# A change to a kernel

A Trainium2 kernel in Tile for eight cores. Each change is traced through the code before it is run; then its result is given, and at the end why.

## The inputs

From the reference program:

~~~python
D_MODEL = 1024
BATCH = 1
SEQ = 2048
DEPTH = 1
GRID_W = 64
CTX_LEN = 256
N_FOURIER_GROUPS = 4
FOURIER_GROUP_DIM = 128
FOURIER_WIDTH = N_FOURIER_GROUPS * FOURIER_GROUP_DIM
NA_HEADS = 8
HEAD_DIM = 64
NA_WIDTH = NA_HEADS * HEAD_DIM
IN_WIDTH = FOURIER_WIDTH + 3 * NA_WIDTH
WIN_ROWS = 8
WIN_COLS = 16
N_BRANCHES = 2
D_FF = 4 * D_MODEL
ROPE_THETA = 10000.0
NORM_EPS = 1e-6
N_MOD = 6
kernel_name = "hybrid_fourier_natten_dit_block"
_drawn_inputs = setup_float32
def setup_float32(seed: int = 0) -> dict:
    key = jax.random.key(0)
    ks = jax.random.split(key, 20)
    nrm = lambda k, shape, s: jax.random.normal(k, shape, jnp.float32) * s
    return {
        "x": nrm(ks[0], (BATCH, SEQ, D_MODEL), 1.0),
        "c": nrm(ks[1], (BATCH, D_MODEL), 1.0),
        "ctx": nrm(ks[2], (BATCH, CTX_LEN, D_MODEL), 1.0),
        "c_ctx": nrm(ks[3], (D_MODEL,), 1.0),
        "w_ada": nrm(ks[4], (DEPTH, D_MODEL, N_MOD * D_MODEL), D_MODEL ** -0.5),
        "b_ada": nrm(ks[5], (DEPTH, N_MOD * D_MODEL), 0.02),
        "norm1_g": 1.0 + nrm(ks[6], (DEPTH, D_MODEL), 0.02),
        "norm2_g": 1.0 + nrm(ks[7], (DEPTH, D_MODEL), 0.02),
        "w_in": nrm(ks[8], (DEPTH, D_MODEL, IN_WIDTH), D_MODEL ** -0.5),
        "q_norm_g": 1.0 + nrm(ks[9], (DEPTH, HEAD_DIM), 0.02),
        "k_norm_g": 1.0 + nrm(ks[10], (DEPTH, HEAD_DIM), 0.02),
        "rpb": nrm(ks[11], (DEPTH, NA_HEADS, 2 * WIN_ROWS - 1, 2 * WIN_COLS - 1), 0.1),
        "w_branch_gate": nrm(ks[12], (DEPTH, D_MODEL, N_BRANCHES * D_MODEL), D_MODEL ** -0.5),
        "w_fourier_out": nrm(ks[13], (DEPTH, FOURIER_WIDTH, D_MODEL), FOURIER_WIDTH ** -0.5),
        "w_attn_out": nrm(ks[14], (DEPTH, NA_WIDTH, D_MODEL), NA_WIDTH ** -0.5),
        "w_out": nrm(ks[15], (DEPTH, D_MODEL, D_MODEL), D_MODEL ** -0.5),
        "w_mlp1": nrm(ks[16], (DEPTH, D_MODEL, D_FF), D_MODEL ** -0.5),
        "w_mlp2": nrm(ks[17], (DEPTH, D_FF, D_MODEL), D_FF ** -0.5),
    }
def setup_float32(seed=0):
    import zlib
    import numpy as np
    out = dict(_drawn_inputs(seed))
    spreads = {}
    factors = {'norm1_g': 8.0, 'norm2_g': 3.38, 'q_norm_g': 8.0, 'k_norm_g': 8.0, 'rpb': 8.0}
    for name, (base, spread) in spreads.items():
        noise = np.random.default_rng([zlib.crc32(name.encode()), seed]).standard_normal(out[name].shape)
        drawn = base * np.exp(spread * noise) if base else spread * noise
        out[name] = __import__('jax').numpy.asarray(drawn.astype(out[name].dtype))
    for name, factor in factors.items():
        out[name] = (out[name] * factor).astype(out[name].dtype)
    return out
def setup_inputs():
    return {k: jnp.asarray(v).astype(jnp.bfloat16) for k, v in setup_float32(0).items()}
~~~

## The kernel

This version passes the check below. Parts that the changes do not touch are left out, as marked.

~~~python
import numpy as np
import concourse.bass as bass
from concourse import mybir
BF = mybir.dt.bfloat16
F16 = mybir.dt.float16
F32 = mybir.dt.float32
ALU = mybir.AluOpType
AF = mybir.ActivationFunctionType
KB = 1024
GROUPS = [list(range(8))]
ENGINES = {getattr(mybir.EngineType, e) for e in ("PE", "SP", "Pool", "DVE", "Activation")}
def input_shard_spec():
    eight = ("core_a", "core_b", "hbm")
    return {
        "ctx": (None, eight, None),
        "rpb": (None, eight, None, None),
    }
def _tables():
    p = np.arange(128)
    ident = np.eye(128, dtype=np.float16)
    block = (p[:, None] // 16 == p[None, :] // 16).astype(np.float16)
    d = np.arange(128)[:, None]
    rt = np.concatenate(
        [np.cos(2 * np.pi * d * np.arange(65)[None] / 128), np.sin(2 * np.pi * d * np.arange(1, 64)[None] / 128)], 1
    ) / 16.0
    ones = np.ones((128, 128), np.float16)
    q, key = p, np.arange(64)
    c = q % 64
    a = q // 64
    cs = np.clip(c - 8, 0, 48)
    col_ok = (key[None] >= cs[:, None]) & (key[None] < cs[:, None] + 16)
    colmask = np.where(col_ok, 0.0, -30000.0)
    rho = np.arange(9)
    row_ok = (rho[None] >= a[:, None]) & (rho[None] < a[:, None] + 8)
    inner = np.where(row_ok[:, :, None] & col_ok[:, None, :], 0.0, -30000.0).reshape(128, 576)
    consts = np.concatenate([ident, block, rt, ones], 1).astype(np.float16)
    masks = np.concatenate([colmask, inner], 1).astype(np.float16)
    loc = 2 * p[:, None] + np.arange(2)[None]
    n = (loc // 128 * 1024 + loc % 128)[:, None, :] + 128 * np.arange(8)[None, :, None]
    k = 128 * np.arange(8)[:, None] + np.arange(128)[None]
    ang = 2 * np.pi * ((n[None, :, :, :, None] * k[:, None, None, None, :]) % 2048) / 2048
    cs_t = (np.stack([np.cos(ang), np.sin(ang)], 4) / 32.0).reshape(8, 128, 4096).astype(np.float16)
    i = p % 16
    freq = 10000.0 ** (-(2.0 * i) / 32.0)
    rope = np.zeros((8, 128, 2, 68), np.float16)
    for r in range(8):
        ang = freq[:, None] * np.concatenate([2 * r + np.array([0, 1, 16, 17]), np.arange(64)])[None]
        rope[r, :, 0], rope[r, :, 1] = np.cos(ang), np.sin(ang)
    flip = np.zeros((128, 128), np.float16)
    flip[p, a * 64 + 63 - c] = 1.0
    return consts, masks, cs_t, rope, flip
def kernel(tc, ins, outs):
# ... lines 53 to 60 left out
    w_gate = ins["w_branch_gate"][0].rearrange("(k p) n -> p k n", p=128)
    w_fo = ins["w_fourier_out"][0].rearrange("(k p) n -> p k n", p=128)
    w_ao = ins["w_attn_out"][0].rearrange("(k p) n -> p k n", p=128)
    w_out = ins["w_out"][0].rearrange("(k p) n -> p k n", p=128)
    w_1 = ins["w_mlp1"][0].rearrange("(k p) n -> p k n", p=128)
    w_2 = ins["w_mlp2"][0].rearrange("(k p) n -> p k n", p=128)
    w_ada = ins["w_ada"][0].rearrange("(p k) n -> p k n", k=8)
    b_ada = ins["b_ada"]
    out = outs[0][0].rearrange("(t r p) n -> p r t n", r=8, t=2)
    with (
        tc.sbuf_pool(name="sb", bufs=1) as pool,
        tc.psum_pool(name="ps", bufs=1) as pp,
        tc.tile_pool(name="dr", bufs=1, space=bass.MemoryType.DRAM) as dpool,
        tc.manual_schedule(engines=ENGINES),
    ):
        cnt = [0]
        def S(name, shape, dt, off):
            cnt[0] += 1
            return pool.tile(shape, dt, name=f"{name}_{cnt[0]}", offset=int(off * KB))
        def mm(shape, dt=F32):
            return pp.tile(shape, dt, name="mm", tag="mm", bufs=3)
        def big(shape, dt=F32):
            return pp.tile(shape, dt, name="big", tag="big", bufs=2)
        def aux(shape, dt=F32):
            return pp.tile(shape, dt, name="aux", tag="aux", bufs=1)
        def after(inst, other, why):
            tc.add_manual_dep(
# ... lines 88 to 90 left out
        chain = []
        def load(dst, src, behind=None):
            d = nc.sync.dma_start(out=dst, in_=src)
            if behind is not None:
                after(d, behind, "the exchange goes first")
            elif len(chain) >= 2:
                after(d, chain[-2], "short DMA queue")
            chain.append(d)
            return d
        xt = S("xt", [128, 2, 1024], BF, 160)
        hxT = S("hxT", [128, 8, 288], F16, 164)
        qT = S("qT", [128, 8, 256], F16, 168.5)
        kT = S("kT", [128, 8, 288], F16, 172.5)
        vT = S("vT", [64, 8, 288], F16, 177)
        th = S("th", [128, 16, 256], F16, 181.5)
        cst = S("cst", [128, 512], F16, 189.5)
        ident, block, rtab, ones = (cst[:, 128 * i : 128 * i + 128] for i in range(4))
        msk = S("msk", [128, 640], F16, 190.5)
        colmask, inner = msk[:, 0:64], msk[:, 64:640]
        yrecv = S("yrecv", [128, 2, 8, 64], F16, 59)
        pall = S("pall", [128, 8, 2, 512], F16, 112)
        sm = 62.0
        ad1 = S("ad1", [128, 4], F32, sm)
        ad1all = S("ad1all", [128, 8, 2, 2], F32, sm + 0.125)
        ad2 = S("ad2", [128, 4], F32, sm + 0.25)
        ad2all = S("ad2all", [128, 4, 8], F32, sm + 0.375)
        sT = S("sT", [128, 8, 2], F16, sm + 0.5)
        gn = S("gn", [128, 64], F32, sm + 0.8125)
        gqk = S("gqk", [128, 16], F32, sm + 0.625)
        modA = S("modA", [128, 16], F32, sm + 0.6875)
        st = S("st", [128, 16], F32, sm + 0.75)
        cT = S("cT", [128, 2, 8], BF, sm + 1.125)
        cE = S("cE", [128, 2, 8], F32, sm + 1.1875)
        epsb = S("epsb", [128, 2], F32, sm + 1.25)
        nmx = S("nmx", [128, 16], F32, sm + 1.3125)
        rsum = S("rsum", [128, 32], F32, sm + 1.375)
        gn_r = S("gn_r", [64, 128], BF, sm + 1.5)
        gq_r = S("gq_r", [8, 16], BF, sm + 1.75)
        nc.scalar.dma_start(out=cT[:, 0], in_=ins["c"][0].rearrange("(p k) -> p k", k=8))
        nc.scalar.dma_start(out=cT[:, 1], in_=ins["c_ctx"].rearrange("(p k) -> p k", k=8))
        nc.scalar.preload_act_table_set("natural_log_exp_and_others")
        pid = nc.sync.partition_id()
        wad1 = S("wad1", [128, 8, 256], BF, 64)
        nc.sync.dma_start(out=xt[:, 0], in_=ins["x"][0][bass.ds(pid * 128, 128)])
        nc.sync.dma_start(out=wad1[:], in_=w_ada[:, :, bass.ds(pid * 256, 256)])
        nc.sync.dma_start(out=xt[:, 1], in_=ins["x"][0][bass.ds(pid * 128 + 1024, 128)])
        ct = S("ct", [32, 1024], BF, 128)
        rp = S("rp", [15, 128], BF, 56)
        rps = S("rps", [15, 31], BF, 56.25)
        nc.scalar.dma_start(out=ct[:], in_=ins["ctx"][0])
        nc.gpsimd.dma_start(out=gq_r[0:4], in_=ins["q_norm_g"][0].rearrange("(j i) -> j i", j=4))
# ... lines 142 to 149 left out
        chain.append(nc.sync.dma_start(out=win[2][:, 4:6], in_=w_in[:, 4:6, 1024:1536]))
# ... lines 151 to 153 left out
        warmed = [0]
        def warm(n):
            for _ in range(n):
                j = warmed[0] % 4
                nc.tensor.matmul(
                    pk[j // 2][:, j % 2], lhsT=zero[:, 0:128], rhs=zero[:], start=warmed[0] < 4, stop=False
                )
                warmed[0] += 1
        warm(12)
        nc.vector.memset(epsb[:, 0:1], 1e-6)
        nc.vector.memset(epsb[:, 1:2], 64e-6)
        with tc.collective(
            replica_groups=GROUPS,
            shared_outs=[ad1all[:], ad2all[:], kT[0:64], vT[:], qT[0:64], pall[:], yrecv[:]],
            sems=7,
        ) as cc:
            s_ad1, s_ad2, s_k, s_q, s_v, s_p, s_y = cc.sems
            nc.scalar.activation(out=cE[:], in_=cT[:], func=AF.Exp, scale=-1.0)
            nc.vector.tensor_scalar(out=cE[:], in0=cE[:], scalar1=1.0, scalar2=None, op0=ALU.add)
            nc.vector.reciprocal(out=cE[:], in_=cE[:])
            nc.vector.tensor_tensor(
                out=sT[:].rearrange("p k c -> p c k"), in0=cE[:], in1=cT[:], op=ALU.mult
            )
            sq = S("sq", [128, 1024], F16, 130)
            sqx = S("sqx", [128, 1024], F16, 136)
            xh = S("xh", [128, 2, 1024], F16, 132)
            ch = S("ch", [32, 1024], F16, 138)
            def rstd(c, pn, bias=None):
                o = st[0:pn, c : c + 1]
                bias = epsb[0:pn, 0:1] if bias is None else bias
                nc.scalar.activation(out=o, in_=o, func=AF.Ln, scale=1.0 / 1024, bias=bias)
                nc.scalar.activation(out=o, in_=o, func=AF.Exp, scale=-0.5)
            nc.vector.tensor_tensor_reduce(
                out=sqx[0:32], in0=ct[:], in1=ct[:], scale=1.0, scalar=0.0, op0=ALU.mult, op1=ALU.add,
                accum_out=st[0:32, 2:3],
            )
            nc.scalar.activation(out=sq[:], in_=xt[:, 0], func=AF.Square, accum_out=st[:, 0:1])
            rstd(0, 128)
            rstd(2, 32)
            nc.scalar.activation(out=sq[:, 0:512], in_=xt[:, 1, 512:1024], func=AF.Square, accum_out=st[:, 3:4])
            nc.scalar.activation(
                out=st[:, 3:4], in_=st[:, 3:4], func=AF.Identity, scale=1.0 / 1024, bias=epsb[:, 0:1]
            )
            grep = S("grep", [8, 8, 16], BF, 61)
            nc.vector.tensor_copy(grep[:], gq_r[:].unsqueeze(1).to_broadcast([8, 8, 16]))
            nc.vector.tensor_scalar(out=xh[:, 0], in0=xt[:, 0], scalar1=st[:, 0:1], scalar2=None, op0=ALU.mult)
            pa = aux([128, 4])
            for m in range(2):
                o = pa[:, 2 * m : 2 * m + 2]
                for k in range(8):
                    nc.tensor.matmul(
                        o, lhsT=wad1[:, k, 128 * m : 128 * m + 128], rhs=sT[:, k], start=k == 0, stop=k == 7
                    )
            ad1_ready = nc.vector.tensor_copy(ad1[:], pa[:])
            nc.vector.tensor_tensor_reduce(
                out=sqx[:, 0:512], in0=xt[:, 1, 0:512], in1=xt[:, 1, 0:512], scale=1.0, scalar=0.0, op0=ALU.mult,
                op1=ALU.add, accum_out=st[:, 1:2],
            )
            rstd(1, 128, st[:, 3:4])
            nc.vector.tensor_scalar(out=ch[:], in0=ct[:], scalar1=st[0:32, 2:3], scalar2=None, op0=ALU.mult)
            n = cc.remote_dma_broadcast_einops(
                ad1all[:].rearrange("p r m c -> p r (m c)"), ad1[:], remote_sem=s_ad1, repeat="R p f -> S p R f"
            )
            cc.wait_inc(s_ad1, n, acquire=[ad1all[:]])
            load(win[2][:, 6:8], w_in[:, 6:8, 1024:1536], behind=ad1_ready)
            chain.append(nc.sync.dma_start(out=win[2][:, 0:4], in_=w_in[:, 0:4, 1024:1536]))
            rope = S("rope", [128, 2, 68], F16, 157)
            nc.sync.dma_start(out=rope[:], in_=t_rope[bass.ds(pid, 1)][0])
            nc.gpsimd.dma_start(out=rps[:], in_=ins["rpb"][0, 0])
            load(win[1][:], w_in[:, :, 512:1024])
            load(win[3][:], w_in[:, :, 1536:2048])
            rpd = dpool.tile([15, 128], BF, name="rpd")
# ... lines 226 to 229 left out
            nc.sync.dma_start(out=rpd[:], in_=rp[:])
            load(win[0][:], w_in[:, :, 0:512])
            flip = S("flip", [128, 128], F16, 56.5)
            nc.sync.dma_start(out=flip[:], in_=t_flip[:, :])
            nc.sync.dma_start(out=msk[:], in_=t_masks[:, :])
            tbf = S("tbf", [128, 14, 64], BF, 57)
            for a in range(2):
                src = bass.AP(rpd[:].tensor, rpd[:].offset + (1 - a) * 128, [[1, 64], [128, 14], [1, 64]])
                nc.sync.dma_start(out=tbf[64 * a : 64 * a + 64], in_=src)
            wg = [S("wg", [128, 8, 512], BF, off) for off in (64, 72, 80, 88)]
            load(wg[0][:], w_gate[:, :, 0:512])
            pg = aux([128, 72])
# ... lines 242 to 246 left out
            wperm, tabs = {}, {}
            def permute(g, ks):
                for k in ks:
                    nc.vector.tensor_copy(
                        wperm[g][:, k].rearrange("p j h i -> p h j i"),
                        win[g][:, k].rearrange("p (h j i) -> p h j i", h=8, j=4),
                    )
            for g, off in ((2, 32), (1, 40)):
                wperm[g] = S("wperm", [128, 8, 4, 8, 16], BF, off)
            nc.vector.tensor_copy(gn[:], pg[:, 0:64])
            nc.vector.tensor_copy(gqk[:, 0:4], pg[:, 64:68])
            permute(2, (4,))
            nc.vector.tensor_scalar(out=xh[:, 1], in0=xt[:, 1], scalar1=st[:, 1:2], scalar2=None, op0=ALU.mult)
            permute(2, (5,))
            px = [mm([128, 4, 256], F16) for _ in range(2)]
            pc = mm([128, 8, 32], F16)
            for k in range(8):
                nc.tensor.transpose(pc[:, k], ch[:, 128 * k : 128 * k + 128], ident[0:32, 0:32])
            for t in range(2):
                for k in range(8):
                    nc.tensor.transpose(
                        px[k // 4][:, k % 4, 128 * t : 128 * t + 128], xh[:, t, 128 * k : 128 * k + 128], ident
                    )
            warm(2)
            shf = ad1all[:, 0:4].rearrange("p r m c -> p (r m) c")
            scl = ad1all[:, 4:8].rearrange("p r m c -> p (r m) c")
            adl = ad1all[:].rearrange("p r m c -> p (r m) c")
            nc.vector.tensor_tensor(
                out=adl, in0=adl, in1=gn[:, 16:32].unsqueeze(2).to_broadcast([128, 16, 2]), op=ALU.add
            )
            for c in range(2):
                nc.vector.scalar_tensor_tensor(
                    out=modA[:, 8 * c : 8 * c + 8], in0=scl[:, :, c], scalar=1.0, in1=gn[:, 0:8],
                    op0=ALU.add, op1=ALU.mult,
                )
            hc = S("hc", [128, 8, 32], F32, 140)
            def context(k0, k1):
                nc.vector.tensor_tensor(
                    out=hc[:, k0:k1], in0=pc[:, k0:k1],
                    in1=modA[:, 8 + k0 : 8 + k1].unsqueeze(2).to_broadcast([128, k1 - k0, 32]), op=ALU.mult
                )
                nc.vector.tensor_tensor(
                    out=hxT[:, k0:k1, 256:288], in0=hc[:, k0:k1],
                    in1=shf[:, k0:k1, 1:2].to_broadcast([128, k1 - k0, 32]), op=ALU.add
                )
            context(4, 8)
            permute(2, (6, 7))
            context(0, 4)
            for k in range(4):
                if k == 2:
                    nc.vector.tensor_scalar(out=gqk[:, 4:8], in0=pg[:, 68:72], scalar1=8.0, scalar2=None, op0=ALU.mult)
                    nc.vector.tensor_scalar(out=gqk[:, 8:16], in0=gqk[:, 0:8], scalar1=-1.0, scalar2=None, op0=ALU.mult)
                nc.vector.tensor_scalar(
# ... lines 300 to 309 left out
            def tables(w):
                T0 = S("T0", [128, 4, 256], F16, 48 + 4 * w)
                T1 = S("T1", [128, 4, 256], F16, 50 + 4 * w)
                for a in range(2):
                    for T, jj, src, neg in ((T0, 0, 0, 0), (T0, 1, 1, 1), (T1, 0, 1, 0), (T1, 1, 0, 0)):
                        j = 2 * a + jj
                        if a:
                            angle = rope[:, src, 4:68].unsqueeze(1).to_broadcast([128, 4, 64])
                        else:
                            angle = rope[:, src, 0:4].unsqueeze(2).to_broadcast([128, 4, 64])
                        o = T[:, j].rearrange("p (r c) -> p r c", r=4)
                        gain = gqk[:, 8 * neg + 4 * w + j : 8 * neg + 4 * w + j + 1]
                        if w:
                            nc.scalar.activation(out=o, in_=angle, func=AF.Copy, scale=gain)
                        else:
                            nc.gpsimd.tensor_scalar(out=o, in0=angle, scalar1=gain, scalar2=None, op0=ALU.mult)
                tabs[w] = (T0, T1)
            tables(1)
            tables(0)
            wad2 = S("wad2", [128, 8, 512], BF, 104)
            csb = S("csb", [128, 8, 2, 2, 128], F16, 96)
            vr = S("vr", [128, 4, 288], F16, 150)
            def project_v(j):
                ps = mm([128, 288])
                for k in range(8):
                    nc.tensor.matmul(
                        ps[:], lhsT=win[3][:, k].rearrange("p (q j) -> p j q", j=4)[:, j], rhs=hxT[:, k],
                        start=k == 0, stop=k == 7,
                    )
                nc.scalar.copy(vr[:, j], ps[:])
                if j == 3:
                    n = cc.remote_dma_broadcast_einops(vT[:], vr[:], remote_sem=s_v, rearrange=pat)
                    cc.wait_inc(s_v, n, acquire=[vT[:]])
                    load(wg[1][:], w_gate[:, :, 512:1024], behind=cc.last_trigger)
                    load(csb[:].rearrange("p a b c d -> p (a b c d)"), t_cs[bass.ds(pid, 1)][0])
# ... lines 345 to 370 left out
            def rotate(w, raw, sqk, nt):
# ... lines 372 to 395 left out
                if w:
                    n = cc.remote_dma_broadcast_einops(kT[0:64], rv, remote_sem=s_k, rearrange=pat)
                    cc.wait_inc(s_k, n, acquire=[kT[0:64]])
                else:
                    n = cc.remote_dma_broadcast_einops(qT[0:64], rv, remote_sem=s_q, rearrange=pat)
                    cc.wait_inc(s_q, n, acquire=[qT[0:64]])
            fT = S("fT", [128, 4, 256], F16, 152.5)
            def four(g):
# ... lines 404 to 410 left out
            def gate(m):
                ps = mm([128, 256])
                for k in range(8):
                    nc.tensor.matmul(
                        ps[:], lhsT=wg[m // 4][:, k, 128 * (m % 4) : 128 * (m % 4) + 128], rhs=hxT[:, k, 0:256],
                        start=k == 0, stop=k == 7,
                    )
                nc.scalar.activation(out=th[:, m], in_=ps[:], func=AF.Tanh, scale=0.5)
# ... lines 419 to 510 left out
            for t in range(2):
# ... lines 512 to 518 left out
                nc.vector.tensor_copy(pq[:, t, 260:512].rearrange("p (g l) -> p g l", g=4), ps[:, :, 65:128])
            n = cc.remote_dma_broadcast_einops(pall[:], pq[:], remote_sem=s_p, repeat="R p a f -> S p R a f")
            cc.wait_inc(s_p, n, acquire=[pall[:]])
            p_sent = cc.last_trigger
            load(wg[2][:], w_gate[:, :, 1024:1536], behind=p_sent)
            load(wad2[:], w_ada[:, :, bass.ds(pid * 512 + 2048, 512)])
            load(wg[3][:], w_gate[:, :, 1536:2048])
            fo = S("fo", [128, 4, 1024], BF, 128)
            load(fo[:], w_fo)
            ao = S("ao", [128, 4, 1024], BF, 136)
            load(ao[:], w_ao)
            wo = S("wo", [128, 8, 1024], BF, 144)
            for h in range(2):
                load(wo[:, :, 512 * h : 512 * h + 512], w_out[:, :, 512 * h : 512 * h + 512])
            def flip_p(t):
                edge, nk, b0 = geom(t)
                pr = live[t]
                pt = mm([128, 7, 128], F16)
                nu = 6 if edge else 7
                for u in range(nu):
                    nc.tensor.transpose(pt[:, u], pr[:, 128 * u : 128 * u + 128], ident)
                pT = S("pT", [128, 7, 128], F16, 19.5 + 1.75 * (t % 2))
                nc.vector.tensor_copy(pT[:, 0:nu], pt[:, 0:nu])
                live[t] = pT
# ... lines 543 to 569 left out
            def spread(t):
                ab = S("ab", [128, 512], F16, 34 + t)
                nc.gpsimd.tensor_tensor(
                    out=ab[:], in0=eo[0][:], in1=eo[1][:], op=ALU.subtract if t else ALU.add
                )
                A = ab[:, 0:260].rearrange("p (g l) -> p g l", g=4)
                B = ab[:, 260:512].rearrange("p (g l) -> p g l", g=4)
                yf = S("yf", [128, 4, 128], F16, 36 + t)
                nc.gpsimd.tensor_copy(yf[:, :, 0:65:64], A[:, :, 0:65:64])
                nc.gpsimd.tensor_tensor(out=yf[:, :, 1:64], in0=A[:, :, 1:64], in1=B, op=ALU.subtract)
                full = yf[:]
                rev = bass.AP(full.tensor, full.offset + 127, [full.ap[0], [128, 4], [-1, 63]])
                nc.gpsimd.tensor_tensor(out=rev, in0=A[:, :, 1:64], in1=B, op=ALU.add)
                return yf
            def flip_y(t, yf):
                pt = mm([128, 4, 128], F16)
                for g in range(4):
                    nc.tensor.transpose(pt[:, g], yf[:, g], ident)
                nc.scalar.copy(yfT[:, :, 128 * t : 128 * t + 128], pt[:])
            uf = S("uf", [128, 8, 256], F16, 40)
            def merge_f(m):
                ps = mm([128, 256])
                for k in range(4):
                    nc.tensor.matmul(
                        ps[:], lhsT=fo[:, k, 128 * m : 128 * m + 128], rhs=yfT[:, k], start=k == 0, stop=k == 3
                    )
                nc.vector.scalar_tensor_tensor(
                    out=uf[:, m], in0=th[:, m], scalar=1.0, in1=ps[:], op0=ALU.add, op1=ALU.mult
                )
            gb = S("gb", [128, 2, 1024], F32, 48)
            dg = [S("dg", [128, 8, 128], F16, 44 + 2 * w) for w in range(2)]
            def diagonal(w):
                col, f = ((0, 0.5), (3, 1.0))[w]
                for k in range(8):
                    nc.gpsimd.tensor_scalar(
                        out=dg[w][:, k], in0=ident, scalar1=ad2all[:, col, k : k + 1], scalar2=f, op0=ALU.mult,
                        op1=ALU.mult,
                    )
            def gains(w):
                for h in range(2):
                    ps = mm([128, 512])
                    nc.tensor.matmul(
                        ps[:], lhsT=ones, rhs=dg[w][:, 4 * h : 4 * h + 4].rearrange("p a b -> p (a b)"),
                        start=True, stop=True,
                    )
                    nc.scalar.copy(gb[:, w, 512 * h : 512 * h + 512], ps[:])
            mod2 = S("mod2", [128, 8], F32, 61.5)
            def finish_ada():
                a2 = ad2all[:].rearrange("p m k -> p (m k)")
                nc.vector.tensor_tensor(out=a2, in0=a2, in1=gn[:, 32:64], op=ALU.add)
                nc.vector.scalar_tensor_tensor(
                    out=mod2[:], in0=ad2all[:, 2], scalar=1.0, in1=gn[:, 8:16], op0=ALU.add, op1=ALU.mult
                )
            def ada2():
                pa = mm([128, 8])
                for m in range(4):
                    o = pa[:, 2 * m : 2 * m + 2]
                    for k in range(8):
                        nc.tensor.matmul(
                            o, lhsT=wad2[:, k, 128 * m : 128 * m + 128], rhs=sT[:, k], start=k == 0, stop=k == 7
                        )
                nc.vector.tensor_copy(ad2[:], pa[:].rearrange("p (m c) -> p m c", c=2)[:, :, 0])
                n = cc.remote_dma_broadcast_einops(
                    ad2all[:].rearrange("p m (h f) -> p (m h) f", h=2), ad2[:], remote_sem=s_ad2,
                    repeat="R p f -> S p R f",
                )
                cc.wait_inc(s_ad2, n, acquire=[ad2all[:]])
            fill = {t: [lambda t=t: gate(t + 2)] for t in range(14)}
            fill[14], fill[15] = [], []
            yfs = {}
            fill[5].append(lambda: seq(0))
            fill[6].append(lambda: seq(1))
            fill[7].append(ada2)
            fill[8].append(lambda: yfs.update({0: spread(0), 1: spread(1)}))
            fill[10].append(finish_ada)
            fill[11].append(lambda: diagonal(0))
            fill[11].append(lambda: flip_y(0, yfs[0]))
            fill[12] += [lambda: flip_y(1, yfs[1]), lambda: diagonal(1)]
            fill[14] += [lambda: merge_f(0), lambda: merge_f(1), lambda: flip_p(15)]
            fill[15] += [lambda: merge_f(2), lambda: gains(0)]
            for t in range(16):
                if t < 15:
                    flip_p(t)
                for f in fill[t]:
                    f()
                if t < 14:
# ... lines 656 to 659 left out
            )
            cc.wait_inc(s_y, n, acquire=[yrecv[:]])
            y_sent = cc.last_trigger
            w1, w2 = [], {}
            for g in range(8):
                w1.append(S("w1", [128, 8, 512], BF, (64, 72, 96, 112, 120, 80, 104, 88)[g]))
                load(w1[g][:], w_1[:, :, 512 * g : 512 * g + 512], behind=y_sent if g == 2 else None)
            nc.scalar.preload_act_table_set("natural_log_exp_and_others")
            for m in range(3, 6):
                merge_f(m)
            gains(1)
            yaT = S("yaT", [128, 4, 256], F16, 38)
            for t in range(2):
                pt = mm([128, 4, 128], F16)
                for g in range(4):
                    nc.tensor.transpose(
# ... lines 676 to 693 left out
        h2T = S("h2T", [128, 8, 256], F16, 164)
        aT = [S("aT", [128, 8, 256], BF, 128 + 4 * q) for q in range(4)]
        for g in range(8):
            h, q = g // 4, g % 4
            w2[g] = S("w2", [128, 8, 512], BF, (0, 8, 16, 24, 32, 40, 144, 152)[g])
            load(w2[g][:], w_2[:, 8 * q : 8 * q + 8, 512 * h : 512 * h + 512])
        def hidden(m, t0, t1):
            nt = t1 - t0
            ps = mm([128, nt])
            for k in range(8):
                nc.tensor.matmul(
                    ps[:], lhsT=w1[m // 4][:, k, 128 * (m % 4) : 128 * (m % 4) + 128], rhs=h2T[:, k, t0:t1],
                    start=k == 0, stop=k == 7,
                )
            rl = S("rl", [128, 256], BF, 186.5 + 0.5 * (m % 2))
            nc.scalar.activation(out=rl[:, 0:nt], in_=ps[:], func=AF.Relu)
            nc.vector.tensor_tensor(out=aT[m // 8][:, m % 8, t0:t1], in0=rl[:, 0:nt], in1=rl[:, 0:nt], op=ALU.mult)
        def wout(t, c0, c1, slot, first=None, square=True):
            ps = big([128, c1 - c0])
            for k in range(8):
# ... lines 714 to 721 left out
            if square:
                squares(t, c0, c1, slot)
        def squares(t, c0, c1, slot):
            nc.scalar.activation(
                out=S("sq2", [128, c1 - c0], F16, 176.5 + 2 * t + c0 / 512)[:], in_=x2[:, t, c0:c1], func=AF.Square,
                accum_out=st[:, 3 + slot : 4 + slot],
            )
        def partial(t):
            c = 3 + 3 * t
            p_ = st[:, c : c + 1]
            nc.vector.tensor_tensor(out=p_, in0=p_, in1=st[:, c + 1 : c + 2], op=ALU.add)
            nc.vector.tensor_scalar(out=p_, in0=p_, scalar1=1.0 / 1024, scalar2=1e-6, op0=ALU.mult, op1=ALU.add)
        def norm(t):
            c = 3 + 3 * t
            r_ = st[:, 10 + t : 11 + t]
            nc.scalar.activation(
                out=r_, in_=st[:, c + 2 : c + 3], func=AF.Ln, scale=1.0 / 1024, bias=st[:, c : c + 1]
            )
            nc.scalar.activation(out=r_, in_=r_, func=AF.Exp, scale=-0.5)
        xh2 = [S("xh2", [128, 1024], F16, 182.5 + 2 * t) for t in range(2)]
        def scaled(t):
            nc.vector.tensor_scalar(
                out=xh2[t][:], in0=x2[:, t], scalar1=st[:, 10 + t : 11 + t], scalar2=None, op0=ALU.mult
            )
        def flip_x(t):
            pt = [mm([128, 4, 128], F16) for _ in range(2)]
            for k in range(8):
                nc.tensor.transpose(pt[k // 4][:, k % 4], xh2[t][:, 128 * k : 128 * k + 128], ident)
            return pt
        def shift(t, pt, ks):
            for k in ks:
                out_ = h2T[:, k, 128 * t : 128 * t + 128]
                if k < 4:
                    nc.vector.tensor_scalar(
                        out=out_, in0=pt[0][:, k], scalar1=mod2[:, k : k + 1], scalar2=ad2all[:, 1, k : k + 1],
                        op0=ALU.mult, op1=ALU.add,
                    )
                else:
                    nc.scalar.activation(
                        out=out_, in_=pt[1][:, k - 4], func=AF.Identity, scale=mod2[:, k : k + 1],
                        bias=ad2all[:, 1, k : k + 1],
                    )
        def hidden_tok(t, g, between=None):
            ps = big([128, 512])
            for k in (4, 5, 0, 1, 6, 7, 2, 3):
                if k == 6 and between is not None:
                    between()
                nc.tensor.matmul(
                    ps[:], lhsT=h2T[:, k, 128 * t : 128 * t + 128], rhs=w1[g][:, k], start=k == 4, stop=k == 3
                )
            rt = S("rt", [128, 512], BF, 56 + g)
            nc.scalar.activation(out=rt[:], in_=ps[:], func=AF.Relu)
            at = S("at", [128, 512], BF, (187.5 if t else 58) + g)
            nc.vector.tensor_tensor(out=at[:], in0=rt[:], in1=rt[:], op=ALU.mult)
            toks[t, g] = at
        def flip_a(t):
            for g in range(2):
                pt = mm([128, 4, 128], BF)
                for u in range(4):
                    nc.tensor.transpose(pt[:, u], toks[t, g][:, 128 * u : 128 * u + 128], identb)
                nc.vector.tensor_copy(aT[0][:, 4 * g : 4 * g + 4, 128 * t : 128 * t + 128], pt[:])
# ... lines 783 to 792 left out
        pa = flip_x(0)
# ... lines 794 to 802 left out
        def second():
            pb = flip_x(1)
            shift(1, pb, (4, 0, 5, 1, 6, 2, 7, 3))
        hidden_tok(0, 1, second)
        hidden_tok(1, 0)
        flip_a(0)
        hidden_tok(1, 1)
        for m in range(8, 10):
            hidden(m, 0, 256)
        flip_a(1)
        for m in range(10, 32):
            hidden(m, 0, 256)
        pieces = [(h, c0, c0 + 256, t) for h in range(2) for c0 in (0, 256) for t in range(2)][:-1]
        pieces += [(1, 256, 384, 1), (1, 384, 512, 1)]
        orecv = [S("orecv", [128, 8, 256], BF, 64 + 4 * q) for q in range(8)]
        with tc.collective(replica_groups=GROUPS, shared_outs=[o[:] for o in orecv], sems=9) as cc:
            stores = {}
            order = {0: (), 1: (0,), 2: (1,), 3: (2,), 4: (3,), 5: (4, 5), 6: (), 7: (), 8: (6, 8)}
            for q, (h, c0, c1, t) in enumerate(pieces):
# ... lines 822 to 833 left out
                n = cc.remote_dma_broadcast_einops(got, ob[:], remote_sem=cc.sems[q], repeat="R p f -> S p R f")
                cc.wait_inc(cc.sems[q], n, acquire=[got])
                stores[q] = (t, slice(512 * h + c0 // 256 * 256, 512 * h + c0 // 256 * 256 + 256))
                for u in order[q]:
# ... lines 838 to 840 left out
~~~

## The check

Each version is built for the chip and then run in the instruction-level simulator with its race detector on. The run must end, and the outputs must be finite and agree with the reference within bounds. A version can fail by a data race, a semaphore race, a deadlock, NaN or inf, wrong values, a read of memory that it has not written, or a refusal by the build. The simulator fills memory that was never written with NaN and refuses most reads of bytes that still belong to an earlier tile. Tile gives a tile its slot at its first write; tiles of one tag take their slots in the order in which the code first writes them, while other ready work may be reordered; a deadlock over slots is found when the kernel is built.

## Change 1, to the kernel above

~~~diff
--- before.py
+++ after.py
@@ -14,6 +14,9 @@
     return {
         "ctx": (None, eight, None),
         "rpb": (None, eight, None, None),
+        "w_ada": (None, eight, None),
+        "c": (None, eight),
+        "c_ctx": (eight,),
     }
 def _tables():
     p = np.arange(128)
@@ -64,7 +67,7 @@
     w_out = ins["w_out"][0].rearrange("(k p) n -> p k n", p=128)
     w_1 = ins["w_mlp1"][0].rearrange("(k p) n -> p k n", p=128)
     w_2 = ins["w_mlp2"][0].rearrange("(k p) n -> p k n", p=128)
-    w_ada = ins["w_ada"][0].rearrange("(p k) n -> p k n", k=8)
+    w_ada = ins["w_ada"][0]
     b_ada = ins["b_ada"]
     out = outs[0][0].rearrange("(t r p) n -> p r t n", r=8, t=2)
     with (
@@ -110,29 +113,31 @@
         yrecv = S("yrecv", [128, 2, 8, 64], F16, 59)
         pall = S("pall", [128, 8, 2, 512], F16, 112)
         sm = 62.0
-        ad1 = S("ad1", [128, 4], F32, sm)
-        ad1all = S("ad1all", [128, 8, 2, 2], F32, sm + 0.125)
-        ad2 = S("ad2", [128, 4], F32, sm + 0.25)
+        ad1 = S("ad1", [128, 32], F32, sm)
+        ad1all = S("ad1all", [128, 16, 2], F32, sm + 0.125)
+        ad2 = S("ad2", [128, 32], F32, sm + 0.25)
         ad2all = S("ad2all", [128, 4, 8], F32, sm + 0.375)
-        sT = S("sT", [128, 8, 2], F16, sm + 0.5)
+        ad1in = S("ad1in", [128, 9, 32], F32, 76)
+        ad2in = S("ad2in", [128, 9, 32], F32, 57)
+        sT = S("sT", [128, 2], F16, sm + 0.5)
         gn = S("gn", [128, 64], F32, sm + 0.8125)
         gqk = S("gqk", [128, 16], F32, sm + 0.625)
         modA = S("modA", [128, 16], F32, sm + 0.6875)
         st = S("st", [128, 16], F32, sm + 0.75)
-        cT = S("cT", [128, 2, 8], BF, sm + 1.125)
-        cE = S("cE", [128, 2, 8], F32, sm + 1.1875)
+        cT = S("cT", [128, 2], BF, sm + 1.125)
+        cE = S("cE", [128, 2], F32, sm + 1.1875)
         epsb = S("epsb", [128, 2], F32, sm + 1.25)
         nmx = S("nmx", [128, 16], F32, sm + 1.3125)
         rsum = S("rsum", [128, 32], F32, sm + 1.375)
         gn_r = S("gn_r", [64, 128], BF, sm + 1.5)
         gq_r = S("gq_r", [8, 16], BF, sm + 1.75)
-        nc.scalar.dma_start(out=cT[:, 0], in_=ins["c"][0].rearrange("(p k) -> p k", k=8))
-        nc.scalar.dma_start(out=cT[:, 1], in_=ins["c_ctx"].rearrange("(p k) -> p k", k=8))
+        wad1 = S("wad1", [128, 2048], BF, 64)
+        nc.sync.dma_start(out=wad1[:], in_=w_ada[:, 0:2048])
+        nc.scalar.dma_start(out=cT[:, 0:1], in_=ins["c"][0].rearrange("(p k) -> p k", k=1))
+        nc.scalar.dma_start(out=cT[:, 1:2], in_=ins["c_ctx"].rearrange("(p k) -> p k", k=1))
         nc.scalar.preload_act_table_set("natural_log_exp_and_others")
         pid = nc.sync.partition_id()
-        wad1 = S("wad1", [128, 8, 256], BF, 64)
         nc.sync.dma_start(out=xt[:, 0], in_=ins["x"][0][bass.ds(pid * 128, 128)])
-        nc.sync.dma_start(out=wad1[:], in_=w_ada[:, :, bass.ds(pid * 256, 256)])
         nc.sync.dma_start(out=xt[:, 1], in_=ins["x"][0][bass.ds(pid * 128 + 1024, 128)])
         ct = S("ct", [32, 1024], BF, 128)
         rp = S("rp", [15, 128], BF, 56)
@@ -159,62 +164,52 @@
                     pk[j // 2][:, j % 2], lhsT=zero[:, 0:128], rhs=zero[:], start=warmed[0] < 4, stop=False
                 )
                 warmed[0] += 1
-        warm(12)
-        nc.vector.memset(epsb[:, 0:1], 1e-6)
+        warm(8)
         nc.vector.memset(epsb[:, 1:2], 64e-6)
         with tc.collective(
             replica_groups=GROUPS,
-            shared_outs=[ad1all[:], ad2all[:], kT[0:64], vT[:], qT[0:64], pall[:], yrecv[:]],
+            shared_outs=[ad1in[:, 0:8], ad2in[:, 0:8], kT[0:64], vT[:], qT[0:64], pall[:], yrecv[:]],
             sems=7,
         ) as cc:
             s_ad1, s_ad2, s_k, s_q, s_v, s_p, s_y = cc.sems
             nc.scalar.activation(out=cE[:], in_=cT[:], func=AF.Exp, scale=-1.0)
             nc.vector.tensor_scalar(out=cE[:], in0=cE[:], scalar1=1.0, scalar2=None, op0=ALU.add)
             nc.vector.reciprocal(out=cE[:], in_=cE[:])
-            nc.vector.tensor_tensor(
-                out=sT[:].rearrange("p k c -> p c k"), in0=cE[:], in1=cT[:], op=ALU.mult
-            )
+            nc.vector.tensor_tensor(out=sT[:], in0=cE[:], in1=cT[:], op=ALU.mult)
             sq = S("sq", [128, 1024], F16, 130)
             sqx = S("sqx", [128, 1024], F16, 136)
             xh = S("xh", [128, 2, 1024], F16, 132)
             ch = S("ch", [32, 1024], F16, 138)
-            def rstd(c, pn, bias=None):
+            def rstd(c, pn, more):
                 o = st[0:pn, c : c + 1]
-                bias = epsb[0:pn, 0:1] if bias is None else bias
-                nc.scalar.activation(out=o, in_=o, func=AF.Ln, scale=1.0 / 1024, bias=bias)
-                nc.scalar.activation(out=o, in_=o, func=AF.Exp, scale=-0.5)
+                nc.gpsimd.tensor_scalar(out=o, in0=o, scalar1=more, scalar2=-0.5, op0=ALU.add, op1=ALU.pow)
             nc.vector.tensor_tensor_reduce(
-                out=sqx[0:32], in0=ct[:], in1=ct[:], scale=1.0, scalar=0.0, op0=ALU.mult, op1=ALU.add,
+                out=sqx[0:32], in0=ct[:], in1=ct[:], scale=1.0 / 1024, scalar=1e-6, op0=ALU.mult, op1=ALU.add,
                 accum_out=st[0:32, 2:3],
             )
-            nc.scalar.activation(out=sq[:], in_=xt[:, 0], func=AF.Square, accum_out=st[:, 0:1])
-            rstd(0, 128)
-            rstd(2, 32)
-            nc.scalar.activation(out=sq[:, 0:512], in_=xt[:, 1, 512:1024], func=AF.Square, accum_out=st[:, 3:4])
+            nc.scalar.activation(out=sq[:], in_=xt[:, 0], func=AF.Square, scale=1.0 / 32, accum_out=st[:, 0:1])
             nc.scalar.activation(
-                out=st[:, 3:4], in_=st[:, 3:4], func=AF.Identity, scale=1.0 / 1024, bias=epsb[:, 0:1]
-            )
+                out=sq[:, 0:512], in_=xt[:, 1, 512:1024], func=AF.Square, scale=1.0 / 32, accum_out=st[:, 3:4]
+            )
+            rstd(2, 32, 0.0)
             grep = S("grep", [8, 8, 16], BF, 61)
             nc.vector.tensor_copy(grep[:], gq_r[:].unsqueeze(1).to_broadcast([8, 8, 16]))
+            pa = aux([128, 32])
+            for m in range(16):
+                nc.tensor.matmul(
+                    pa[:, 2 * m : 2 * m + 2], lhsT=wad1[:, 128 * m : 128 * m + 128], rhs=sT[:], start=True, stop=True
+                )
+            ad1_ready = nc.vector.tensor_copy(ad1[:], pa[:])
+            n = cc.remote_dma_broadcast_einops(ad1in[:, 0:8], ad1[:], remote_sem=s_ad1, repeat="R p f -> S p R f")
+            cc.wait_inc(s_ad1, n, acquire=[ad1in[:, 0:8]])
+            nc.vector.tensor_scalar(out=ch[:], in0=ct[:], scalar1=st[0:32, 2:3], scalar2=None, op0=ALU.mult)
+            nc.vector.tensor_tensor_reduce(
+                out=sqx[:, 0:512], in0=xt[:, 1, 0:512], in1=xt[:, 1, 0:512], scale=1.0 / 1024, scalar=1e-6,
+                op0=ALU.mult, op1=ALU.add, accum_out=st[:, 1:2],
+            )
+            rstd(0, 128, 1e-6)
             nc.vector.tensor_scalar(out=xh[:, 0], in0=xt[:, 0], scalar1=st[:, 0:1], scalar2=None, op0=ALU.mult)
-            pa = aux([128, 4])
-            for m in range(2):
-                o = pa[:, 2 * m : 2 * m + 2]
-                for k in range(8):
-                    nc.tensor.matmul(
-                        o, lhsT=wad1[:, k, 128 * m : 128 * m + 128], rhs=sT[:, k], start=k == 0, stop=k == 7
-                    )
-            ad1_ready = nc.vector.tensor_copy(ad1[:], pa[:])
-            nc.vector.tensor_tensor_reduce(
-                out=sqx[:, 0:512], in0=xt[:, 1, 0:512], in1=xt[:, 1, 0:512], scale=1.0, scalar=0.0, op0=ALU.mult,
-                op1=ALU.add, accum_out=st[:, 1:2],
-            )
             rstd(1, 128, st[:, 3:4])
-            nc.vector.tensor_scalar(out=ch[:], in0=ct[:], scalar1=st[0:32, 2:3], scalar2=None, op0=ALU.mult)
-            n = cc.remote_dma_broadcast_einops(
-                ad1all[:].rearrange("p r m c -> p r (m c)"), ad1[:], remote_sem=s_ad1, repeat="R p f -> S p R f"
-            )
-            cc.wait_inc(s_ad1, n, acquire=[ad1all[:]])
             load(win[2][:, 6:8], w_in[:, 6:8, 1024:1536], behind=ad1_ready)
             chain.append(nc.sync.dma_start(out=win[2][:, 0:4], in_=w_in[:, 0:4, 1024:1536]))
             rope = S("rope", [128, 2, 68], F16, 157)
@@ -232,7 +227,7 @@
             flip = S("flip", [128, 128], F16, 56.5)
             nc.sync.dma_start(out=flip[:], in_=t_flip[:, :])
             nc.sync.dma_start(out=msk[:], in_=t_masks[:, :])
-            tbf = S("tbf", [128, 14, 64], BF, 57)
+            tbf = S("tbf", [128, 14, 64], BF, 158)
             for a in range(2):
                 src = bass.AP(rpd[:].tensor, rpd[:].offset + (1 - a) * 128, [[1, 64], [128, 14], [1, 64]])
                 nc.sync.dma_start(out=tbf[64 * a : 64 * a + 64], in_=src)
@@ -253,11 +248,13 @@
                     )
             for g, off in ((2, 32), (1, 40)):
                 wperm[g] = S("wperm", [128, 8, 4, 8, 16], BF, off)
+            nc.vector.tensor_scalar(out=xh[:, 1], in0=xt[:, 1], scalar1=st[:, 1:2], scalar2=None, op0=ALU.mult)
             nc.vector.tensor_copy(gn[:], pg[:, 0:64])
             nc.vector.tensor_copy(gqk[:, 0:4], pg[:, 64:68])
+            nc.vector.tensor_copy(
+                ad1in[:, 8].rearrange("p (m c) -> p m c", c=2), pg[:, 16:32].unsqueeze(2).to_broadcast([128, 16, 2])
+            )
             permute(2, (4,))
-            nc.vector.tensor_scalar(out=xh[:, 1], in0=xt[:, 1], scalar1=st[:, 1:2], scalar2=None, op0=ALU.mult)
-            permute(2, (5,))
             px = [mm([128, 4, 256], F16) for _ in range(2)]
             pc = mm([128, 8, 32], F16)
             for k in range(8):
@@ -268,11 +265,10 @@
                         px[k // 4][:, k % 4, 128 * t : 128 * t + 128], xh[:, t, 128 * k : 128 * k + 128], ident
                     )
             warm(2)
-            shf = ad1all[:, 0:4].rearrange("p r m c -> p (r m) c")
-            scl = ad1all[:, 4:8].rearrange("p r m c -> p (r m) c")
-            adl = ad1all[:].rearrange("p r m c -> p (r m) c")
-            nc.vector.tensor_tensor(
-                out=adl, in0=adl, in1=gn[:, 16:32].unsqueeze(2).to_broadcast([128, 16, 2]), op=ALU.add
+            shf, scl = ad1all[:, 0:8], ad1all[:, 8:16]
+            nc.vector.tensor_reduce(
+                out=ad1all[:].rearrange("p m c -> p (m c)"), in_=ad1in[:].rearrange("p r f -> p f r"),
+                axis=mybir.AxisListType.X, op=ALU.add,
             )
             for c in range(2):
                 nc.vector.scalar_tensor_tensor(
@@ -290,7 +286,7 @@
                     in1=shf[:, k0:k1, 1:2].to_broadcast([128, k1 - k0, 32]), op=ALU.add
                 )
             context(4, 8)
-            permute(2, (6, 7))
+            permute(2, (5, 6, 7))
             context(0, 4)
             for k in range(4):
                 if k == 2:
@@ -326,7 +322,7 @@
                 tabs[w] = (T0, T1)
             tables(1)
             tables(0)
-            wad2 = S("wad2", [128, 8, 512], BF, 104)
+            wad2 = S("wad2", [128, 4096], BF, 104)
             csb = S("csb", [128, 8, 2, 2, 128], F16, 96)
             vr = S("vr", [128, 4, 288], F16, 150)
             def project_v(j):
@@ -521,7 +517,7 @@
             cc.wait_inc(s_p, n, acquire=[pall[:]])
             p_sent = cc.last_trigger
             load(wg[2][:], w_gate[:, :, 1024:1536], behind=p_sent)
-            load(wad2[:], w_ada[:, :, bass.ds(pid * 512 + 2048, 512)])
+            load(wad2[:], w_ada[:, 2048:6144])
             load(wg[3][:], w_gate[:, :, 1536:2048])
             fo = S("fo", [128, 4, 1024], BF, 128)
             load(fo[:], w_fo)
@@ -596,44 +592,41 @@
                 nc.vector.scalar_tensor_tensor(
                     out=uf[:, m], in0=th[:, m], scalar=1.0, in1=ps[:], op0=ALU.add, op1=ALU.mult
                 )
-            gb = S("gb", [128, 2, 1024], F32, 48)
-            dg = [S("dg", [128, 8, 128], F16, 44 + 2 * w) for w in range(2)]
-            def diagonal(w):
-                col, f = ((0, 0.5), (3, 1.0))[w]
-                for k in range(8):
-                    nc.gpsimd.tensor_scalar(
-                        out=dg[w][:, k], in0=ident, scalar1=ad2all[:, col, k : k + 1], scalar2=f, op0=ALU.mult,
-                        op1=ALU.mult,
-                    )
-            def gains(w):
-                for h in range(2):
-                    ps = mm([128, 512])
-                    nc.tensor.matmul(
-                        ps[:], lhsT=ones, rhs=dg[w][:, 4 * h : 4 * h + 4].rearrange("p a b -> p (a b)"),
-                        start=True, stop=True,
-                    )
-                    nc.scalar.copy(gb[:, w, 512 * h : 512 * h + 512], ps[:])
+            gb = S("gb", [128, 2, 1024], F16, 48)
+            gd = dpool.tile([16, 128], F16, name="gd")
+            gcol = S("gcol", [128, 16], F16, 44)
+            grow = S("grow", [16, 128], F16, 44.25)
+            def gains():
+                ps = mm([128, 128])
+                nc.tensor.matmul(ps[0:16], lhsT=gcol[:], rhs=ident, start=True, stop=True)
+                nc.scalar.copy(grow[:], ps[0:16])
+                nc.gpsimd.dma_start(out=gd[:], in_=grow[:])
+                nc.gpsimd.dma_start(
+                    out=gb[:].rearrange("p w f -> p (w f)"), in_=bass.AP(gd[:].tensor, gd[:].offset, [[0, 128], [1, 2048]])
+                )
             mod2 = S("mod2", [128, 8], F32, 61.5)
             def finish_ada():
-                a2 = ad2all[:].rearrange("p m k -> p (m k)")
-                nc.vector.tensor_tensor(out=a2, in0=a2, in1=gn[:, 32:64], op=ALU.add)
+                nc.vector.tensor_reduce(
+                    out=ad2all[:].rearrange("p m k -> p (m k)"), in_=ad2in[:].rearrange("p r f -> p f r"),
+                    axis=mybir.AxisListType.X, op=ALU.add,
+                )
                 nc.vector.scalar_tensor_tensor(
                     out=mod2[:], in0=ad2all[:, 2], scalar=1.0, in1=gn[:, 8:16], op0=ALU.add, op1=ALU.mult
                 )
+                for w, (col, f) in enumerate(((0, 0.5), (3, 1.0))):
+                    nc.gpsimd.tensor_scalar(
+                        out=gcol[:, 8 * w : 8 * w + 8], in0=ad2all[:, col], scalar1=f, scalar2=None, op0=ALU.mult
+                    )
             def ada2():
-                pa = mm([128, 8])
-                for m in range(4):
-                    o = pa[:, 2 * m : 2 * m + 2]
-                    for k in range(8):
-                        nc.tensor.matmul(
-                            o, lhsT=wad2[:, k, 128 * m : 128 * m + 128], rhs=sT[:, k], start=k == 0, stop=k == 7
-                        )
-                nc.vector.tensor_copy(ad2[:], pa[:].rearrange("p (m c) -> p m c", c=2)[:, :, 0])
-                n = cc.remote_dma_broadcast_einops(
-                    ad2all[:].rearrange("p m (h f) -> p (m h) f", h=2), ad2[:], remote_sem=s_ad2,
-                    repeat="R p f -> S p R f",
-                )
-                cc.wait_inc(s_ad2, n, acquire=[ad2all[:]])
+                pa = mm([128, 32])
+                for m in range(32):
+                    nc.tensor.matmul(
+                        pa[:, m : m + 1], lhsT=wad2[:, 128 * m : 128 * m + 128], rhs=sT[:, 0:1], start=True, stop=True
+                    )
+                nc.vector.tensor_copy(ad2[:], pa[:])
+                nc.vector.tensor_copy(ad2in[:, 8], gn[:, 32:64])
+                n = cc.remote_dma_broadcast_einops(ad2in[:, 0:8], ad2[:], remote_sem=s_ad2, repeat="R p f -> S p R f")
+                cc.wait_inc(s_ad2, n, acquire=[ad2in[:, 0:8]])
             fill = {t: [lambda t=t: gate(t + 2)] for t in range(14)}
             fill[14], fill[15] = [], []
             yfs = {}
@@ -642,11 +635,10 @@
             fill[7].append(ada2)
             fill[8].append(lambda: yfs.update({0: spread(0), 1: spread(1)}))
             fill[10].append(finish_ada)
-            fill[11].append(lambda: diagonal(0))
             fill[11].append(lambda: flip_y(0, yfs[0]))
-            fill[12] += [lambda: flip_y(1, yfs[1]), lambda: diagonal(1)]
+            fill[12] += [lambda: flip_y(1, yfs[1]), gains]
             fill[14] += [lambda: merge_f(0), lambda: merge_f(1), lambda: flip_p(15)]
-            fill[15] += [lambda: merge_f(2), lambda: gains(0)]
+            fill[15] += [lambda: merge_f(2), lambda: merge_f(3)]
             for t in range(16):
                 if t < 15:
                     flip_p(t)
@@ -664,10 +656,8 @@
             for g in range(8):
                 w1.append(S("w1", [128, 8, 512], BF, (64, 72, 96, 112, 120, 80, 104, 88)[g]))
                 load(w1[g][:], w_1[:, :, 512 * g : 512 * g + 512], behind=y_sent if g == 2 else None)
-            nc.scalar.preload_act_table_set("natural_log_exp_and_others")
-            for m in range(3, 6):
+            for m in range(4, 6):
                 merge_f(m)
-            gains(1)
             yaT = S("yaT", [128, 4, 256], F16, 38)
             for t in range(2):
                 pt = mm([128, 4, 128], F16)
@@ -724,20 +714,20 @@
         def squares(t, c0, c1, slot):
             nc.scalar.activation(
                 out=S("sq2", [128, c1 - c0], F16, 176.5 + 2 * t + c0 / 512)[:], in_=x2[:, t, c0:c1], func=AF.Square,
-                accum_out=st[:, 3 + slot : 4 + slot],
+                scale=1.0 / 32, accum_out=st[:, 3 + slot : 4 + slot],
             )
         def partial(t):
             c = 3 + 3 * t
-            p_ = st[:, c : c + 1]
-            nc.vector.tensor_tensor(out=p_, in0=p_, in1=st[:, c + 1 : c + 2], op=ALU.add)
-            nc.vector.tensor_scalar(out=p_, in0=p_, scalar1=1.0 / 1024, scalar2=1e-6, op0=ALU.mult, op1=ALU.add)
+            nc.vector.scalar_tensor_tensor(
+                out=st[:, c : c + 1], in0=st[:, c : c + 1], scalar=1e-6, in1=st[:, c + 1 : c + 2], op0=ALU.add,
+                op1=ALU.add,
+            )
         def norm(t):
             c = 3 + 3 * t
-            r_ = st[:, 10 + t : 11 + t]
-            nc.scalar.activation(
-                out=r_, in_=st[:, c + 2 : c + 3], func=AF.Ln, scale=1.0 / 1024, bias=st[:, c : c + 1]
-            )
-            nc.scalar.activation(out=r_, in_=r_, func=AF.Exp, scale=-0.5)
+            nc.gpsimd.tensor_scalar(
+                out=st[:, 10 + t : 11 + t], in0=st[:, c + 2 : c + 3], scalar1=st[:, c : c + 1], scalar2=-0.5,
+                op0=ALU.add, op1=ALU.pow,
+            )
         xh2 = [S("xh2", [128, 1024], F16, 182.5 + 2 * t) for t in range(2)]
         def scaled(t):
             nc.vector.tensor_scalar(
@@ -763,11 +753,11 @@
                     )
         def hidden_tok(t, g, between=None):
             ps = big([128, 512])
-            for k in (4, 5, 0, 1, 6, 7, 2, 3):
+            for k in (4, 5, 0, 1, 6, 2, 3, 7):
                 if k == 6 and between is not None:
                     between()
                 nc.tensor.matmul(
-                    ps[:], lhsT=h2T[:, k, 128 * t : 128 * t + 128], rhs=w1[g][:, k], start=k == 4, stop=k == 3
+                    ps[:], lhsT=h2T[:, k, 128 * t : 128 * t + 128], rhs=w1[g][:, k], start=k == 4, stop=k == 7
                 )
             rt = S("rt", [128, 512], BF, 56 + g)
             nc.scalar.activation(out=rt[:], in_=ps[:], func=AF.Relu)
@@ -804,13 +794,12 @@
             pb = flip_x(1)
             shift(1, pb, (4, 0, 5, 1, 6, 2, 7, 3))
         hidden_tok(0, 1, second)
-        hidden_tok(1, 0)
+        for m in range(3):
+            hidden(m, 128, 256)
         flip_a(0)
-        hidden_tok(1, 1)
-        for m in range(8, 10):
-            hidden(m, 0, 256)
-        flip_a(1)
-        for m in range(10, 32):
+        for m in range(3, 8):
+            hidden(m, 128, 256)
+        for m in range(8, 32):
             hidden(m, 0, 256)
         pieces = [(h, c0, c0 + 256, t) for h in range(2) for c0 in (0, 256) for t in range(2)][:-1]
         pieces += [(1, 256, 384, 1), (1, 384, 512, 1)]
~~~

### Trace

1. The diff, hunk by hunk.
 - Shard spec: `w_ada`, `c`, `c_ctx` become sharded eight ways along the model dimension.
 - `w_ada` view: plain [128, 6144].
 - Tiles: `ad1`, `ad2` become [128,32] F32. `ad1all` becomes [128,16,2]. New `ad1in` (76 KB) and `ad2in` (57 KB), each [128,9,32] F32. `sT`, `cT`, `cE` shrink to two columns. `wad1` becomes [128,2048] at 64.
 - Prologue: `warm(8)`, the `epsb` column 0 memset is gone, `shared_outs` change, `rstd` moves to Pool with pow, 16 single matmuls, and the broadcast comes earlier.
 - `tbf` moves from 57 to 158.
 - Bias goes into `ad1in[:, 8]`; `xh[:, 1]` and `permute` move.
 - A reduce over nine slots replaces the bias add.
 - `wad2` and its load.
 - `gb` becomes F16; `diagonal` and the old `gains` give way to `gcol`, `grow`, `gd` (DRAM) and two Pool DMAs; `finish_ada` and `ada2` are rewritten.
 - Fill lists and merge ranges; one table preload is removed.
 - `squares`, `partial`, `norm` are rescaled.
 - `hidden_tok` k order; second token half of m 0..7 by `hidden`.

2. Sharding. Each core now holds 128 rows of `w_ada` and 128 values of `c`, so `rearrange("(p k) -> p k", k=1)` gives [128,1]. Row p of the weights and entry p of `c` come from the same shard. The product is a partial sum over 128 of 1024 rows, and adding the eight partials is independent of core order.

3. First projection. m=0 takes columns 0..127 into `pa[:, 0:2]`, m=8 takes 1024..1151 into `pa[:, 16:18]`, m=15 takes 1920..2047 into `pa[:, 30:32]`. All groups share one bank and each has `start=True`. Does a later start destroy an earlier result? The Trainium skill's PSUM page says `first_mm` clears bits, not data, and each group is a single matmul, so nothing needs a lost bit. The tile is 128 bytes per partition.

4. Exchange. `ad1in[:, 0:8]` is [128,8,32] with sender on the middle axis; `ad1[:]` is [128,32]. "R p f -> S p R f" fits, as "R p a f" did for `pall`. Slot 8 gets `pg[:, 16:32]` repeated over c, the values that `gn[:, 16:32]` holds. The reduce reads "p r f -> p f r" as [128,32,9] and writes [128,32]. The result at m, c is channel 128m+p; `shf` is m 0..7 and `scl` m 8..15, as `modA` and `context` index. Slot 8 is written by DVE before the reduce, and slots 0..7 are acquired by `wait_inc`. The local write and remote writes touch different bytes. `pg` is the second `aux` tile with bufs=1; it waits for the copy to `ad1`, which waits only on matmuls.

5. Placement in bytes. `ad1in` spans 76 KB to 77.125 KB; `wad1` ends at 68. `wg[1]` at 72..80 covers it, but its load stands after the reduce in code and behind the V trigger. Could a peer still write there? The reduce has waited for all eight senders. `pall` is likewise covered by `w1` at 112 and 120 inside the same collective, so a shared output can be retired inside it. `ad2in` spans 57..58.125; `flip` ends at 56.75, `yrecv` starts at 59, and `rt`/`at` come after `finish_ada`. The offsets of `win` and other tiles in left-out lines cannot be formed.

6. `tbf` is 14·64·2 = 1792 bytes, 158..159.75. `rope` ends at about 157.27 and `xt` starts at 160. `wo` (144..160) now covers it. Are there `tbf` reads after the `wo` load? Its reader appears to be `bias_tables`, in lines left out. The `wo` region already covers `rope`, `vr` and `fT`. The printed lines show no read after the load; this stays open as a risk.

7. Small tiles near 62 KB: `ad1` 0..128 bytes, `ad1all` 128..256, `ad2` 256..384, `ad2all` 384..512, `sT` from 512. No overlap.

8. `epsb[:, 0:1]` is no longer written. The printed uses were `rstd` and the Identity, both gone. The q/k norm needs sum over 64 plus 64e-6, which is column 1: the factor 8.0 sits on one gain only and the other cancels against the score scale. `rotate` is left out, but the arithmetic points to column 1.

9. Norm values. Column 0: sum of (x/32)² is mean square; Pool adds 1e-6 and takes power -0.5. Column 2: scale 1/1024 with scalar 1e-6, then adds 0.0. Column 1: half mean plus 1e-6, plus column 3, the other half. If `scalar` were added per element instead of once, the shift would be at most about 1e-3 against a mean near 1, so the values survive either reading. `st` is SBUF, so Pool may read it; an AP scalar with an immediate was already used on Pool in `diagonal`. The Trainium skill does not say whether Pool takes pow.

10. Second norm. `squares` gives sums over 1024; `partial` adds columns c, c+1 and 1e-6; `norm` adds c+2 and takes the power. Consistent, provided left-out lines fill the slots through `squares`. Dropping the Ln/Exp preload matches the loss of Ln and Exp here.

11. `warm(8)`: j=0..3 start and j=4..7 follow without start. Each region is a bank of its own, so no start clears another region's bits; the next matmul there adds zeros. With 8, every region gets its start, so 12 was not needed for defined bits.

12. Second projection. m=0 uses `wad2` columns 0..127 (global 2048 on), m=31 columns 3968..4095. Flat m is mod·8+k, matching `ad2all` "p (m k)" and `gn[:, 32:64]`. `wad2` is 8 KB as before, at 104. `ad2in[:, 8]` is filled in `ada2` at t=7, and the reduce runs at t=10 after the acquire.

13. Gains. `gcol[p, 8w+k]` is the scaled modulation; the matmul with `ident` gives `ps[m, p]`, 16 rows. `grow` goes to `gd`, flat index w·1024+128k+p, broadcast to `gb`. Is the read of `gd` ordered after its write? It uses `bass.AP(gd[:].tensor, ...)`, the form by which `rpd` is read back, so Tile sees the same tensor, and the second DMA waits on the first's completion. `gb` is 48..52, over `T0`/`T1` of w=0, read long before by the rotation. Pool waits for `grow`, whose chain needs only earlier Pool work (`gcol` at t=10): no cycle. An F16 `gb` as an elementwise operand is legal.

14. Merges: 0,1 at t=14, then 2,3, then `range(4, 6)`; none is lost or repeated among the printed ones.

15. MLP tail. In `hidden_tok`, start at k=4 and stop at k=7 match first and last of (4,5,0,1,6,2,3,7); `between` still fires at k=6. `hidden(m,128,256)` for m 0..7 fills `aT[0][:, m, 128:256]`; `flip_a(0)` fills columns 0:128. Together they cover what two `flip_a` calls covered. `h2T[:, k, 128:256]` is written in `second` before these. The mm tag has 3 slots; `flip_x(1)` takes two, freed by `shift`, which waits on the transposes and otherwise on earlier work, such as the writes of `mod2` and `ad2all`. No cycle over slots.

16. `permute(2, (5, 6, 7))` after `context(4, 8)` only delays weights; PE's transposes feeding `context` come earlier on its queue, so DVE is not left waiting on a projection.

17. Weighing. No printed line gives a certain fault. The riskiest new accesses are `tbf` under `wo`, with its reader unseen, and pow on Pool. The riskiest printed one is `ad1in` under `wg[1]`, closed by `load(wg[1][:], ..., behind=cc.last_trigger)` standing after the reduce. A pass is the forecast; a stale read (G) or a build refusal (H) would be the likeliest surprise.

Verdict before the run: it passes the check (chance of passing: 75 in 100).

### Result

The version was refused by the build.

~~~text
AssertionError: tensor_scalar on nc.gpsimd: op0=add and op1=pow must each be one of bypass, add, subtract, mult, max, min, is_equal, is_gt, is_ge, is_le, is_lt, the Pool engine's TENSOR_SCALAR op set (neuron-cc: NCC_IXCG966 "Instruction engine check failed (Pool)"; a bit-vector op pair is a Vector-engine-only form there, NCC_IBIR766). not_equal and the bit-vector ops run on nc.vector.tensor_scalar; divide, pow, mod and abs_max on neither engine's tensor_scalar
~~~

## Trying a fix

The message refuses one `nc.gpsimd.tensor_scalar` whose `op0` is add and `op1` is pow: pow is outside the listed Pool set, and neither Pool nor Vector `tensor_scalar` takes it. The change put that pair in `rstd`, which the code reaches first through `rstd(2, 32, 0.0)`, and again in `norm`. Steps 9 and 17 named pow on Pool only as a risk. Moving the line to `nc.vector` would meet the same refusal. A repair has to supply (mean + eps)^-0.5 on an engine that can form it: `AF.Ln` with the addend as bias, then `AF.Exp` with scale -0.5, as before the change. The new 1/1024 scaling stays. The addend 1e-6 is again taken from `epsb[:, 0:1]`, whose memset the change dropped, and the second norm regains its table preload.

~~~diff
--- before.py
+++ after.py
@@ -166,4 +166,5 @@
                 warmed[0] += 1
         warm(8)
+        nc.vector.memset(epsb[:, 0:1], 1e-6)
         nc.vector.memset(epsb[:, 1:2], 64e-6)
         with tc.collective(
@@ -183,5 +184,6 @@
             def rstd(c, pn, more):
                 o = st[0:pn, c : c + 1]
-                nc.gpsimd.tensor_scalar(out=o, in0=o, scalar1=more, scalar2=-0.5, op0=ALU.add, op1=ALU.pow)
+                nc.scalar.activation(out=o, in_=o, func=AF.Ln, bias=more)
+                nc.scalar.activation(out=o, in_=o, func=AF.Exp, scale=-0.5)
             nc.vector.tensor_tensor_reduce(
                 out=sqx[0:32], in0=ct[:], in1=ct[:], scale=1.0 / 1024, scalar=1e-6, op0=ALU.mult, op1=ALU.add,
@@ -208,5 +210,5 @@
                 op0=ALU.mult, op1=ALU.add, accum_out=st[:, 1:2],
             )
-            rstd(0, 128, 1e-6)
+            rstd(0, 128, epsb[:, 0:1])
             nc.vector.tensor_scalar(out=xh[:, 0], in0=xt[:, 0], scalar1=st[:, 0:1], scalar2=None, op0=ALU.mult)
             rstd(1, 128, st[:, 3:4])
@@ -657,4 +659,5 @@
                 w1.append(S("w1", [128, 8, 512], BF, (64, 72, 96, 112, 120, 80, 104, 88)[g]))
                 load(w1[g][:], w_1[:, :, 512 * g : 512 * g + 512], behind=y_sent if g == 2 else None)
+            nc.scalar.preload_act_table_set("natural_log_exp_and_others")
             for m in range(4, 6):
                 merge_f(m)
@@ -725,8 +728,7 @@
         def norm(t):
             c = 3 + 3 * t
-            nc.gpsimd.tensor_scalar(
-                out=st[:, 10 + t : 11 + t], in0=st[:, c + 2 : c + 3], scalar1=st[:, c : c + 1], scalar2=-0.5,
-                op0=ALU.add, op1=ALU.pow,
-            )
+            r_ = st[:, 10 + t : 11 + t]
+            nc.scalar.activation(out=r_, in_=st[:, c + 2 : c + 3], func=AF.Ln, bias=st[:, c : c + 1])
+            nc.scalar.activation(out=r_, in_=r_, func=AF.Exp, scale=-0.5)
         xh2 = [S("xh2", [128, 1024], F16, 182.5 + 2 * t) for t in range(2)]
         def scaled(t):
~~~

Both printed uses of pow are gone, and exp(-0.5 ln(mean + eps)) gives the same norm, with the division by 1024 still done in the sums. Scalar waits only on Vector sums that need nothing later from Scalar, so no cycle appears. No space is added. The build stopped early, so later faults may have been hidden: `tbf` under `wo`, whose reader is left out, and the reuse of `ad1in` bytes by `wg[1]`. A pass is more likely than not. Chance of passing: 70 in 100.

The patched version passed the check.

The run confirms that the build accepts `AF.Ln` then `AF.Exp` in `rstd` and `norm`, and that the outputs agree with the reference; the patched version was not run on a chip. The patch cures the fault. It gives up the add and the root on Pool, and it brings back the `epsb[:, 0:1]` memset and the second table preload that the change had dropped. No run tested the preload alone. "Scalar waits only on Vector sums" is false: `rstd(0, 128, epsb[:, 0:1])` reads Scalar's own `Square` sum and Vector's memset. The calls of `partial` and `norm` are in left-out lines, so for the second norm the claim that no cycle appears could not be read from the print; the run bears it out. Untried: Pool could keep the add alone, sparing `epsb[:, 0:1]`.

## Why change 1 failed

The deciding rule comes from the build's message: an operator must belong to the set that the engine's `tensor_scalar` accepts, whatever its operands are, and the power operator is in neither Pool's set nor Vector's. The kernel before the change was protected because it took both reciprocal roots on the Scalar engine, through two table functions. The first call of `rstd` in code order is the likely one refused; `norm` breaks the same rule.

On a chip. The build refuses this version, so no program exists and nothing reaches a chip.

The trace in hindsight. Step 9 went wrong. It came to the very instruction and left open whether Pool takes pow. Its support, "an AP scalar with an immediate was already used on Pool in `diagonal`", tests operand kinds only: `diagonal` uses `ALU.mult` twice. No `ALU.pow` appears in the printed kernel before the change. That should have given a build refusal more weight in the forecast; the op list itself stands only in the message.

Step 10 repeated the miss, calling `norm` "Consistent" on its arithmetic alone. Step 17 named pow on Pool, then still forecast a pass; its "No printed line gives a certain fault" was false, since the printed `op1=ALU.pow` on `nc.gpsimd.tensor_scalar` is refused outright.

Step 11 says "j=4..7"; `j` is `warmed[0] % 4`, so those are `warmed[0]` values 4 to 7, with `j` again 0 to 3.

Step 6's open risk, `tbf` at 158 under `wo`, did not come true: the patched version leaves both placements as they were and passed the check.

To carry over. When a change moves arithmetic to another engine's `tensor_scalar`, check each `op0` and `op1` against that engine's legal set as well as the operands; an operator that appears nowhere in the passing code, here `ALU.pow` on Pool, is a build risk of its own.
